# A change to a kernel

A Trainium2 kernel in raw Bass. Each change is traced through the code before it is run; then its result is given, and at the end why.

## The inputs

From the reference program:

~~~python
D_MODEL = 2048
BATCH = 1
SEQ = 256
DEPTH = 1
DN_HEADS = 16
DN_DK = 128
DN_DV = 128
DN_CONV = 4
DN_CHUNK = 64
DN_QK = DN_HEADS * DN_DK
DN_V = DN_HEADS * DN_DV
DA_HEADS = 16
DA_HEAD_DIM = 64
DA_V_DIM = 2 * DA_HEAD_DIM
DA_QK = DA_HEADS * 2 * DA_HEAD_DIM
DA_V = DA_HEADS * DA_V_DIM
Q_BLOCK = 128
D_FF = -(-8 * D_MODEL // (3 * 256)) * 256
DEEPNORM_ALPHA = (2 * DEPTH) ** 0.25
DEEPNORM_BETA = (8 * DEPTH) ** -0.25
LN_EPS = 1e-5
RMS_EPS = 1e-6
IN_SIZES = (DN_QK, DN_QK, DN_V, DN_V, DN_HEADS, DN_HEADS, DA_QK, DA_QK, DA_V, D_MODEL, D_MODEL)
D_IN = sum(IN_SIZES)
kernel_name = 'hybrid_gdn_diffattn_alibi_deepnorm'
_drawn_inputs = setup_inputs
def setup_inputs(seed: int = 0) -> dict:
    key = jax.random.key(seed)
    ks = jax.random.split(key, 16)
    f32 = jnp.float32
    bounds = _partition_bounds()
    def dense(k, shape, fan_in, gain=1.0):
        return jax.random.normal(k, shape, f32) * (gain * fan_in ** -0.5)
    col_scale = np.ones((D_IN,), np.float32)
    col_scale[bounds[2]:bounds[3]] = DEEPNORM_BETA
    col_scale[bounds[8]:bounds[9]] = DEEPNORM_BETA
    x = jax.random.normal(ks[0], (BATCH, SEQ, D_MODEL), f32)
    w_in = dense(ks[1], (DEPTH, D_MODEL, D_IN), D_MODEL) * jnp.asarray(col_scale)
    conv_w = dense(ks[2], (DEPTH, DN_CONV, 2 * DN_QK + DN_V), DN_CONV)
    a_log = jnp.log(jax.random.uniform(ks[3], (DEPTH, DN_HEADS), f32, 1.0, 16.0))
    dt = jnp.exp(jax.random.uniform(ks[4], (DEPTH, DN_HEADS), f32, math.log(1e-3), math.log(1e-1)))
    dt_bias = dt + jnp.log(-jnp.expm1(-dt))
    dn_norm_w = 1.0 + 0.02 * jax.random.normal(ks[5], (DEPTH, DN_DV), f32)
    da_lambda = 0.1 * jax.random.normal(ks[6], (DEPTH, 4, DA_HEAD_DIM), f32)
    da_norm_w = 1.0 + 0.02 * jax.random.normal(ks[7], (DEPTH, DA_V_DIM), f32)
    w_branch_a = dense(ks[8], (DEPTH, DN_V, D_MODEL), DN_V, DEEPNORM_BETA)
    w_branch_b = dense(ks[9], (DEPTH, DA_V, D_MODEL), DA_V, DEEPNORM_BETA)
    w_out = dense(ks[10], (DEPTH, D_MODEL, D_MODEL), D_MODEL, DEEPNORM_BETA)
    ln_g = 1.0 + 0.02 * jax.random.normal(ks[11], (DEPTH, 2, D_MODEL), f32)
    ln_b = 0.02 * jax.random.normal(ks[12], (DEPTH, 2, D_MODEL), f32)
    w_gate = dense(ks[13], (DEPTH, D_MODEL, D_FF), D_MODEL, DEEPNORM_BETA)
    w_up = dense(ks[14], (DEPTH, D_MODEL, D_FF), D_MODEL, DEEPNORM_BETA)
    w_down = dense(ks[15], (DEPTH, D_FF, D_MODEL), D_FF, DEEPNORM_BETA)
    return {'x': x, 'w_in': w_in, 'conv_w': conv_w, 'a_log': a_log, 'dt_bias': dt_bias,
            'dn_norm_w': dn_norm_w, 'da_lambda': da_lambda, 'da_norm_w': da_norm_w,
            'w_branch_a': w_branch_a, 'w_branch_b': w_branch_b, 'w_out': w_out,
            'ln_g': ln_g, 'ln_b': ln_b, 'w_gate': w_gate, 'w_up': w_up, 'w_down': w_down}
def setup_inputs(seed=0):
    import zlib
    import numpy as np
    out = dict(_drawn_inputs(seed))
    spreads = {}
    factors = {'a_log': 3.048, 'dn_norm_w': 8.0, 'da_lambda': 3.354, 'da_norm_w': 8.0}
    for name, (base, spread) in spreads.items():
        noise = np.random.default_rng([zlib.crc32(name.encode()), seed]).standard_normal(out[name].shape)
        drawn = base * np.exp(spread * noise) if base else spread * noise
        out[name] = __import__('jax').numpy.asarray(drawn.astype(out[name].dtype))
    for name, factor in factors.items():
        out[name] = (out[name] * factor).astype(out[name].dtype)
    return out
~~~

## The kernel

This version passes the check below. Parts that the changes do not touch are left out, as marked.

~~~python
import math
from contextlib import ExitStack
import numpy as np
import concourse.bass as bass
from concourse import mybir
F32 = mybir.dt.float32
I32 = mybir.dt.int32
F32R = mybir.dt.float32r
ALU = mybir.AluOpType
ACT = mybir.ActivationFunctionType
X = mybir.AxisListType.X
P = 128
D = 2048
SEQ = 256
TOK = SEQ // P
KC = D // P
HEADS = 16
HB = 4
NB = HEADS // HB
CH = 64
SB = 32
CONV = 4
D_FF = -(-8 * D // (3 * 256)) * 256
NG = 512
# ... lines 25 to 32 left out
CONV_LINKS, BUILD_LINKS, SCAN_LINKS, DA_LINKS = 12, 13, 7, 25
OT_SLOTS = (12, 14)
OT_TURN = {11: 3, 12: 4, 14: 2, 18: 1, 20: 3, 21: 3}
OT_HI = 29
V_TURN = {21: 1, 22: 3, 23: 3, 27: 3, 28: 2, 29: 2, 30: 1, 31: 1}
TURN = range(1, 7)
TURN_HI = 8
# ... lines 40 to 46 stand in the diff
TPG = KC // TK
RING = 4
AHEAD = 3
ALPHA = 2.0 ** 0.25
LAMBDA_INIT = 0.8 - 0.6 * math.exp(0.0)
LN_EPS = 1e-5
RMS_EPS = 1e-6
# ... lines 54 to 63 left out
CONST = {}
_at = 0
for _n, _w in [("ident", P), ("after", P), ("same", P), ("upto", CH), ("eye", CH), ("incl", CH),
               ("pairs", CH), ("level", LEVELS * CH), ("negdist", 3 * P), ("slopes", HEADS)]:
    CONST[_n] = (_at, _at + _w)
    _at += _w
NCONST = _at
PARAM = {}
_at = 0
for _n, _w in [("conv", NB * 3 * HB * CONV), ("dnw", P), ("daw", P), ("dt", HEADS), ("alog", HEADS)]:
# ... lines 74 to 80 stand in the diff
NDS = 56
def build(nc, xT, xrow, weights, w_ab, consts, early, params, lam_in, ln_in, out):
    ctx = ExitStack()
    def sb(name, shape, dt=F32):
        return ctx.enter_context(nc.sbuf_tensor(name, shape, dt))
    def sem(name):
        return ctx.enter_context(nc.semaphore(name))
    with ctx:
        act_x = sb("act_x", [P, 2, KC, SEQ], F32R)
        act_a = sb("act_a", [P, 2, KC, SEQ], F32R)
        dn = ExitStack()
        def tmp(name, shape):
            return dn.enter_context(nc.sbuf_tensor(name, shape, F32))
        cT = tmp("cT", [P, 3, HB, SEQ])
        decm = tmp("decm", [P, 8, P])
        AT = tmp("AT", [P, 8, P])
        QKT = tmp("QKT", [P, 8, P])
        TTf = tmp("TTf", [P, 8, P])
        T = tmp("T", [P, 8, CH])
        Pm = tmp("Pm", [P, 8, CH])
        Tc = tmp("Tc", [P, 8, SB])
        TTc = tmp("TTc", [P, 8, SB])
        Pc = tmp("Pc", [P, 8, SB])
        masks = tmp("masks", [P, 7, SB])
        vr = tmp("vr", [P, 2, HB, P])
        ktail = tmp("ktail", [P, HB, P])
        vn = tmp("vn", [P, 2, HB, P])
# ... lines 108 to 115 stand in the diff
        y = gates[:, 0]
        lnp = gates[:, 1]
        raw = sb("raw", [P, RING, TK, NG])
        whi = sb("whi", [P, RING, TK, NG], F32R)
        wlo = sb("wlo", [P, RING, TK, NG], F32R)
        cst = sb("cst", [P, NCONST])
# ... lines 122 to 131 stand in the diff
        g_all = sb("g_all", [P, TOK * HEADS])
        pz = sb("pz", [P, 4, TOK * HEADS])
        lnst = sb("lnst", [P, TOK, 4, 6])
        lnmv = sb("lnmv", [P, TOK, 2])
        hraw = sb("hraw", [P, TOK, NG])
        qT = sb("qT", [P, HB, SEQ])
        kT = sb("kT", [P, HB, SEQ])
        vda = sb("vda", [P, TOK, NG])
        soft = sb("soft", [P, 9 * P])
# ... lines 141 to 148 left out
        B = [ctx.enter_context(nc.psum_tensor(f"B{i}", [P, NG], F32)) for i in range(4)]
        def c(name):
            a, b = CONST[name]
            return cst[:, a:b]
# ... lines 153 to 155 left out
        ident = c("ident")
        B4 = [b[:, :].rearrange("p (h d) -> p h d", h=HB) for b in B]
# ... lines 158 to 161 left out
        def bc(ap, n):
            return ap.unsqueeze(2).broadcast_to([P, ap.shape[1], n])
        def rep(ap, m):
            return ap.unsqueeze(1).broadcast_to([P, m, ap.shape[1]])
        def d_(name):
            a, b = DS[name]
            return dsm[:, a:b]
        def by_body(ap):
            return ap.rearrange("p (j h) -> p j h", h=HB)
        def flat(ap):
            return ap.rearrange("p a b -> p (a b)")
        def units(buf):
            return buf[:, :, :, :].rearrange("p t h d -> p (t h) d")
        xt4 = [cT[:, 0], cT[:, 1], cT[:, 2], flat(units(vn)).rearrange("p (h s) -> p h s", h=HB)]
        xres = [b[:, :, :].rearrange("p h s -> p (h s)").rearrange("p (t n) -> p t n", t=TOK) for b in (qT, kT)]
# ... lines 177 to 182 stand in the diff
        vr8, vn8, od8 = units(vr), units(vn), units(od)
        zs8 = zs[:, :, :].rearrange("p t n -> p (t n)").rearrange("p (i d) -> p i d", d=P)
        def ring(r):
            return whi[:, r], wlo[:, r]
        def stay(i):
            return [flat(act_b[:, f, 4 * i:4 * i + 4, :]).rearrange("p (k n) -> p k n", k=TK) for f in range(2)]
# ... lines 189 to 195 left out
        raw_full = [sem(f"raw_full{i}") for i in range(RING)]
        hi_done = sem("hi_done")
        lo_done = sem("lo_done")
        tile_used = sem("tile_used")
        evac = [sem("evac_even"), sem("evac_odd")]
        xt_full = [sem(f"xt_full{i}") for i in range(len(XP))]
        half_full = [sem(f"half_full{i}") for i in range(HALVED)]
        ab_full = sem("ab_full")
        first_hi = sem("first_hi")
# ... lines 205 to 210 stand in the diff
        xres_used = sem("xres_used")
        out_full = sem("out_full")
# ... lines 213 to 221 stand in the diff
            dve_qkT pe_s dve_s1 dve_mx act_exp dve_pd pe_pT act_pT pe_pv act_oss dve_oh2 pe_oT2
            act_oT2 dve_oT2 dve_m pe_mT dve_turn act_mT dve_mT dve_qs pool_rs dve_ss pool_rinv dve_os pool_os pool_chain conv_chain build_chain scan_chain da_chain gain_chain""".split()
        N = {n: sem(n) for n in once + counted}
        class Chain:
            def __init__(self, eng, sm_, base=0):
                self.eng, self.sem, self.base, self.n = eng, sm_, base, 0
            def mark(self, ins):
                self.n += 1
                ins.then_inc(self.sem, 1)
                return self.base + self.n
            def until(self, count):
                self.eng.wait_ge(self.sem, count)
# ... lines 234 to 261 left out
        def _(sp):
# ... lines 263 to 275 left out
            sp.dma_start(w_first, w_ab.rearrange("p (k c) -> p k c", c=2 * HEADS)).then_inc(ab_full, 16)
# ... lines 277 to 288 left out
            sp.dma_start(vda[:, 0, 0:4 * CH], lam_in).then_inc(const_full, 16)
# ... lines 290 to 292 left out
            sp.wait_ge(N["dve_oT2"], 1 + HEADS)
# ... lines 294 to 307 left out
            at = out_m + 6
            with sp.Fori(at, total // RING) as m:
                later(m)
            sp.wait_ge(N["dve_x1"], 8)
            sp.dma_start(lnp, ln_in[1]).then_inc(ln_full, 16)
            for i in range(8):
                t, cq = divmod(i, 4)
                sp.wait_ge(N["dve_x1"], 8 + i + 1)
# ... lines 316 to 319 left out
        def _(pe):
            def mm(o, l, r, start=True, stop=True):
                return nc.tensor.matmul(o, l, r, start=start, stop=stop)
# ... lines 323 to 363 left out
            def prologue(s):
# ... lines 365 to 377 left out
                if s == 5:
                    pe.wait_ge(const_full, 48)
                    pe.wait_ge(N["act_abT"], 1)
                    pe.wait_ge(N["dve_two"], 1)
                    for t in range(TOK):
                        last = mm(B[1][:, 32 * t:32 * t + 32], oh[0:4 * HEADS, t, :], pz[0:4 * HEADS, 3, :])
                    last.then_inc(N["pe_abT"], 1)
# ... lines 385 to 391 stand in the diff
                need = {4: 4, 6: 5}
                if s in need:
                    pe.wait_ge(x_hi, need[s])
                    pe.wait_ge(x_lo, need[s])
            def turn_conv(j, kind, half):
                pe.wait_ge(evac[[0, 1, 0][kind]], 2 * j + [1, 1, 2][kind])
                pe.wait_ge(N["dve_conv"], 1 + 6 * j + 2 * kind + (0 if kind == 0 else half))
                if kind == half == 0 and not isinstance(j, int):
                    pe.wait_ge(N["act_sqq"], 1 + j)
                for i in range(2):
                    for t in range(TOK):
                        h = 2 * half + i
                        last = nc.tensor.transpose(conv_bank(kind, half)[:, i * SEQ + t * P:i * SEQ + (t + 1) * P],
                                                   hraw[:, t, h * P:(h + 1) * P], ident)
                last.then_inc(N["pe_conv"], 1)
            def dn_conv(j, s):
                for kind, slots in enumerate(CONV_SLOTS):
                    for half in range(2):
                        if s == (slots[0] if kind == 0 else slots[half]):
                            turn_conv(j, kind, half)
            def waits_end():
                pe.sem_inc(N["pe_passed"], 1)
# ... lines 414 to 432 stand in the diff
                    last.then_inc(N["pe_ktok"], 1)
                if s == 14:
                    pe.wait_ge(N["act_sqk"], 1 + 2 * j + 2)
                    pe.wait_ge(N["dve_ktail"], 1 + j + 1)
                    for t in range(TOK):
                        for h in range(HB):
                            kc = cT[:, 0, h, t * P:(t + 1) * P]
                            last = mm(B4[2 + t][:, h, :], kc, kc)
                    last.then_inc(N["pe_kk"], 1)
                if 17 <= s < 17 + 2 * ROUNDS:
                    r, odd = divmod(s - 17, 2)
                    if not odd:
                        pe.wait_ge(N["dve_t"], 1 + (ROUNDS + 1) * j + r + 1)
# ... lines 446 to 454 left out
                        last.then_inc(N["pe_p"], 1)
                    else:
                        pe.wait_ge(N["dve_p"], 1 + ROUNDS * j + r + 1)
# ... lines 458 to 467 left out
                        last.then_inc(N["pe_t"], 1)
                if s == 27:
                    pe.wait_ge(N["dve_t"], 1 + (ROUNDS + 1) * (j + 1))
                    pe.wait_ge(N["act_tt"], 1 + j + 1)
# ... lines 472 to 483 left out
                if s == 28:
                    pe.wait_ge(N["act_silu"], 1 + 3 * j + 3)
# ... lines 486 to 489 left out
            def dn_scan(j, s, alone=False):
# ... lines 491 to 496 left out
                if s == 1:
                    pe.wait_ge(N["dve_vn"], 1 + 2 * j + 1)
                    pe.wait_ge(N["dve_qk"], 1 + 2 * j + 2)
# ... lines 500 to 598 left out
            def first_up(n, g):
                pe.wait_ge(evac[0], g)
                for t in range(TOK):
                    for f in range(TPG):
                        if f % 2 == 0:
                            pe.wait_ge(N["dve_x1T"], 4 * t + f // 2 + 1)
# ... lines 605 to 618 left out
            pe.wait_ge(N["dve_oT2"], 1 + HEADS)
            g0 = 4 * NB + 2
# ... lines 621 to 626 left out
            def turn_x1(t, cq):
                i = 4 * t + cq
                pe.wait_ge(N["act_xn"], i + 1)
                if i >= 4:
                    pe.wait_ge(N["act_x1f"], i - 3)
# ... lines 632 to 634 left out
                last.then_inc(N["pe_x1T"], 1)
            for i in range(4):
                pe.wait_ge(evac[i % 2], g0 + NB + i // 2)
# ... lines 638 to 644 left out
                else:
# ... lines 646 to 648 left out
                    end.then_inc(N["pe_y"], 1)
# ... lines 650 to 656 left out
            def down(piece, n, g, tiles, buf, cnt, place):
                pe.wait_ge(N["dve_mT"], 1 + cnt - 1)
                for i in range(4):
                    pe.wait_ge(evac[i % 2], g + i // 2)
                    if piece == 2 and i == 3:
                        for t in range(TOK):
                            for q in range(tiles):
# ... lines 664 to 667 left out
                                elif q == tiles - 1:
                                    end.then_inc(N["pe_y"], 1)
# ... lines 670 to 678 left out
        def _(act):
            def copy(o, i, scale=1.0):
                return nc.scalar.activation(o, i, ACT.Copy, scale=scale)
            def split(n, s):
                if isinstance(n, int) and n + s + AHEAD >= N_TILES:
                    return
                rounds, r = divmod(s + AHEAD, RING)
                act.wait_ge(raw_full[r], (16 // RING) * n + 16 * (rounds + 1))
                act.wait_ge(tile_used, n + s)
                copy(whi[:, r], raw[:, r]).then_inc(hi_done, 1)
            def split_to(m, used, at):
                act.wait_ge(raw_full[m % RING], 16 * (m // RING + 1))
                act.wait_ge(tile_used, used)
                copy(at[0], raw[:, m % RING]).then_inc(hi_done, 1)
            def x_in(i):
                a, b = XP[i]
                act.wait_ge(xt_full[i], 16)
                copy(act_x[:, 0, a:b, :], xt(a, b)).then_inc(x_hi, 1)
            def w_in(i):
                if i < HALVED:
                    act.wait_ge(half_full[i], 16)
                    copy(whi[:, i, 0], raw[:, i, 0]).then_inc(first_hi, 1)
                    act.wait_ge(raw_full[i], 16)
                    copy(whi[:, i, 1], raw[:, i, 1]).then_inc(hi_done, 1)
                else:
                    act.wait_ge(raw_full[i], 16)
                    copy(whi[:, i], raw[:, i]).then_inc(hi_done, 1)
# ... lines 706 to 709 left out
            def prologue(s):
                if s == 0:
                    x_in(4)
                    act.wait_ge(ab_full, 16)
                    copy(w_ab2[:, :, 0:2 * HEADS], w_first).then_inc(N["act_ab2"], 1)
                if s == 5:
# ... lines 716 to 727 left out
                    last.then_inc(N["act_beta"], 1)
                    act.wait_ge(N["dve_lam"], 1)
                    nc.scalar.activation(lam[:, :], lam[:, :], ACT.Exp).then_inc(N["act_lam"], 1)
                    act.wait_ge(x_lo, len(XP))
                if s == 9:
                    act.wait_ge(N["pe_sc0"], 1)
                    for t in range(TOK):
                        for f, at in (("eg", 0), ("tail", 32)):
                            a0 = SC[f][0] + 4 * t
                            last = nc.scalar.activation(scal[:, :, a0:a0 + 4],
# ... lines 738 to 747 stand in the diff
                last.then_inc(evac[pair], 1)
            def dn_evac(n, i, j):
                act.wait_ge(tile_used, n)
                if i < 3:
                    act.wait_ge(N["pe_conv"], 1 + 6 * j + 2 * i)
                    rows_out(i % 2, lambda t: hraw[:, t, :])
# ... lines 754 to 756 left out
            def dn_conv(j, s):
                for kind, slots in enumerate(CONV_SLOTS):
                    if s in slots:
# ... lines 760 to 764 left out
                        for i in range(2):
                            h = 2 * half + i
                            last = nc.scalar.activation(cT[:, kind, h, :], conv_bank(kind, half)[:, i * SEQ:(i + 1) * SEQ], ACT.Copy,
                                                        scale=cw[:, kind, h, CONV - 1:CONV])
                        last.then_inc(N["act_tap"], 1)
                    if s == slots[1] + 1:
# ... lines 771 to 792 stand in the diff
                    for t in range(TOK):
                        for h in range(HB):
                            i = HB * t + h
                            last = nc.scalar.activation(QKT[:, i, :], B4[3 - 2 * t][:, h, :], ACT.Square,
                                                        accum_out=d_("ss")[:, i:i + 1])
                        last.then_inc(N["act_sqk"], 1)
                if s == 25:
                    act.wait_ge(N["dve_t"], 1 + (ROUNDS + 1) * j + ROUNDS)
# ... lines 801 to 806 left out
                    last.then_inc(N["act_tt"], 1)
                if s == 27:
                    act.wait_ge(N["dve_t"], 1 + (ROUNDS + 1) * (j + 1))
                    act.wait_ge(N["act_tt"], 1 + j + 1)
# ... lines 811 to 813 left out
                    copy(Pm[0:CH, HB:8, :], B8[1][0:CH, HB:8, :]).then_inc(N["act_p21"], 1)
                if s == 28:
                    act.wait_ge(N["pe_x21"], 1 + j + 1)
                    copy(TTf[0:CH, 0:HB, CH:P], B8[2][0:CH, 0:HB, :], -1.0)
                    copy(TTf[0:CH, HB:8, CH:P], B8[1][0:CH, 0:HB, :], -1.0).then_inc(N["act_x21"], 1)
            def dn_scan(j, s, alone=False):
                if s == 1:
                    act.wait_ge(N["pe_so"], 1 + 2 * j + 1)
                    copy(S[:, :, :], B4[2]).then_inc(N["act_s"], 1)
                    act.wait_ge(N["pe_so"], 1 + 2 * j + 2)
                    act.wait_ge(N["dve_od"], 1 + j)
                    copy(od[:, 0], B4[3]).then_inc(N["act_o0"], 1)
                if s == 5:
                    act.wait_ge(N["dve_o1"], 1 + j + 1)
                    nc.scalar.activation(QKT[:, :, :], od8, ACT.Square).then_inc(N["act_osq"], 1)
# ... lines 829 to 832 left out
                if alone and s - 1 in OT_SLOTS:
                    t = OT_SLOTS.index(s - 1)
                    act.wait_ge(N["pe_oT"], 1 + t + 1)
                    copy(hi(act_a, HB * j, HB, t * P, (t + 1) * P), B4[2 + t]).then_inc(N["act_oT"], 1)
                if not alone and s == OT_HI:
                    act.wait_ge(N["dve_od"], 1 + j + 1)
                    copy(hi(act_a, HB * j, HB), qT[:, :, :]).then_inc(N["act_oT"], 2)
# ... lines 840 to 866 left out
            def da_mix(j, s):
                for h, s0 in enumerate(HEAD_SLOTS):
                    if s == s0 + 1:
                        act.wait_ge(N["dve_mx"], 1 + HB * j + h + 1)
                        for r, (a, b) in enumerate([(0, P), (P, 3 * P)]):
                            for m in range(2):
                                i = 2 * r + m
                                last = nc.scalar.activation(pr[:, m, a:b], pr[:, m, a:b], ACT.Exp,
                                                            bias=sm[:, 28 + i:29 + i], accum_out=sm[:, 32 + i:33 + i])
                        last.then_inc(N["act_exp"], 1)
                for h, s0 in enumerate(HEAD_SLOTS):
# ... lines 878 to 883 left out
                    if s == s0 + 4:
                        act.wait_ge(N["pe_pT"], 1 + HB * j + h + 1)
                        act.wait_ge(N["pe_pv"], 1 + HB * j + h)
                        copy(pT[:, :], B[0][:, 0:3 * P]).then_inc(N["act_pT"], 1)
                    if s == OT2_SLOTS[h]:
                        act.wait_ge(N["pe_oT2"], 1 + HB * j + h + 1)
                        copy(hi(act_b, HB * j + h, 1), B[0][:, 0:SEQ].unsqueeze(1)).then_inc(N["act_oT2"], 1)
# ... lines 891 to 898 left out
            def gates_late(s):
                if 24 <= s < 30:
# ... lines 901 to 905 left out
                    nc.scalar.activation(g, g, ACT.Sigmoid).then_inc(N["act_sig"], 1)
            body(N_GB, gb_evac, [lambda s: da_mix(NB - 1, s), gates_late])
            def turn_rows(n, place):
                buf, k = place
                act.wait_ge(N["pe_mT"], 1 + n + 1)
                for t in range(TOK):
                    copy(hi(buf, k, 4, t * P, (t + 1) * P), B4[t]).then_inc(N["act_mT"], 1)
            def split_turned(n, place):
                act.wait_ge(N["dve_turn"], 1 + n + 1)
                copy(hi(*place, 4), turned).then_inc(N["act_mT"], 2)
# ... lines 916 to 923 left out
            def normalize(i, t, cq):
                act.wait_ge(N["act_var"], TOK * i + t + 1)
                yv = y[:, t, cq * NG:(cq + 1) * NG]
                nc.scalar.activation(yv, yv, ACT.Identity, bias=sm[:, 60 + t:61 + t], scale=sm[:, 58 + t:59 + t]
                                     ).then_inc(N["act_xn"], 1)
            def gain_x1(t, cq):
                i = 4 * t + cq
                act.wait_ge(N["pe_x1T"], i + 1)
                if i == 0:
                    act.wait_ge(N["dve_lnT"], 1)
                if i >= 4:
                    act.wait_ge(N["dve_x1T"], i - 3)
                for q in range(4):
                    k = 4 * cq + q
                    last = nc.scalar.activation(xf[i % 4][:, q, :], B4[i % 4][:, q, :], ACT.Identity,
                                                bias=lnT[:, KC + k:KC + k + 1], scale=lnT[:, k:k + 1])
                last.then_inc(N["act_x1f"], 1)
            def round_x1(t, cq):
                i = 4 * t + cq
                act.wait_ge(N["act_x1f"], i + 1)
                copy(act_a[:, 0, 4 * cq:4 * cq + 4, t * P:(t + 1) * P], xf[i % 4]).then_inc(N["act_x1T"], 1)
# ... lines 945 to 980 left out
            def up(n, g, cnt, place, cq=None):
                first = isinstance(n, int) and n == N_FFN
                for s in range(TPG - 1 if first else 0, 2 * TPG):
# ... lines 984 to 987 left out
                    if s == TPG - 1:
                        act.wait_ge(tile_used, n + TPG)
                        act.wait_ge(N["dve_m"], 1 + cnt)
                        if first:
                            act.wait_ge(N["dve_x1T"], 8)
# ... lines 993 to 1008 left out
            for t in range(TOK):
                act.wait_ge(N["dve_var"], t + 1)
                nc.scalar.activation(sm[:, 58 + t:59 + t], sm[:, 56 + t:57 + t], ACT.Sqrt).then_inc(N["act_root"], 1)
        @block.gpsimd
        def _(pool):
# ... lines 1014 to 1016 left out
            ch = Chain(pool, N["pool_chain"], 1)
# ... lines 1018 to 1027 left out
            for j in range(NB + 1):
                if j > 0:
                    pool.wait_ge(N["dve_qs"], 1 + j)
                    root(d_("rs"), d_("qs")).then_inc(N["pool_rs"], 1)
                if j < NB:
                    pool.wait_ge(N["dve_ss"], 1 + j + 1)
                    ch(root(d_("rk"), d_("ss")))
                    G.tensor_tensor(d_("rinv"), d_("rk"), d_("ss"), ALU.mult).then_inc(N["pool_rinv"], 1)
# ... lines 1036 to 1039 left out
        def _(dve):
            V = nc.vector
            def tt(o, a, b, op):
                return V.tensor_tensor(o, a, b, op)
            def ts(o, a, s1, op0, s2=None, op1=None):
                if op1 is None:
                    return V.tensor_scalar(o, a, s1, None, op0)
                return V.tensor_scalar(o, a, s1, s2, op0, op1)
            def stt(o, a, s, b, op0, op1):
                return V.scalar_tensor_tensor(out=o, in0=a, scalar=s, in1=b, op0=op0, op1=op1)
            def seed(o, x):
                return ts(o.bitcast(I32), x.bitcast(I32), -0.5, ALU.mult, float(0x5F3759DF), ALU.add)
            def split(n, s):
                if isinstance(n, int) and n + s + AHEAD >= N_TILES:
                    return
                r = (s + AHEAD) % RING
                dve.wait_ge(hi_done, n + s + AHEAD + 1)
                dve.wait_ge(tile_used, n + s)
                tt(wlo[:, r], raw[:, r], whi[:, r], ALU.subtract).then_inc(lo_done, 1)
            def split_to(m, used, at):
                dve.wait_ge(hi_done, m + 1)
                dve.wait_ge(tile_used, used)
                tt(at[1], raw[:, m % RING], at[0], ALU.subtract).then_inc(lo_done, 1)
            pro = Chain(dve, N["pro_chain"])
# ... lines 1064 to 1066 left out
            def x_in(i):
                a, b = XP[i]
                dve.wait_ge(x_hi, i + 1)
                tt(act_x[:, 1, a:b, :], xt(a, b), act_x[:, 0, a:b, :], ALU.subtract).then_inc(x_lo, 1)
            def w_in(i):
                if i < HALVED:
                    dve.wait_ge(first_hi, i + 1)
                    tt(wlo[:, i, 0], raw[:, i, 0], whi[:, i, 0], ALU.subtract).then_inc(first_lo, 1)
                    dve.wait_ge(hi_done, i + 1)
                    tt(wlo[:, i, 1], raw[:, i, 1], whi[:, i, 1], ALU.subtract).then_inc(lo_done, 1)
                else:
                    dve.wait_ge(hi_done, i + 1)
                    tt(wlo[:, i], raw[:, i], whi[:, i], ALU.subtract).then_inc(lo_done, 1)
# ... lines 1080 to 1083 left out
            def prologue(s):
# ... lines 1085 to 1093 left out
                if s == 11:
                    m0, e0 = CONST["pairs"][0], CONST["eye"][0]
                    for q in range(4):
                        a, f = slice(q * SB, (q + 1) * SB), q % 2 * SB
                        V.tensor_copy(masks[a, 0:6, :], cst[a, m0:m0 + 6 * CH].rearrange("p (m c) -> p m c", c=CH)
                                      [:, :, f:f + SB])
                        V.tensor_copy(masks[a, 6, :], cst[a, e0 + f:e0 + f + SB])
                if s == 4:
                    a0 = CONST["negdist"][0]
# ... lines 1103 to 1109 stand in the diff
                                    ).then_inc(N["dve_lam"], 1)
                if s == 5:
                    dve.wait_ge(const_full, 48)
                    dve.wait_ge(N["pe_abT"], 1)
                    for t in range(TOK):
                        pro(tt(pz[:, 0, t * HEADS:(t + 1) * HEADS], B[1][:, 32 * t + HEADS:32 * t + 2 * HEADS], par[:, slice(*PARAM["dt"])],
                               ALU.add))
                    stt(pz[:, 1, :], pz[:, 0, :], -1.0, pz[:, 0, :], ALU.mult, ALU.max).then_inc(N["dve_sc0"], 1)
# ... lines 1118 to 1122 left out
                    pro(tt(r2, r, r, ALU.mult))
                    pro(ts(e, r2, 2.0 / 17, ALU.mult))
                    for k in range(7, 0, -1):
                        pro(stt(e, e, 2.0 / (2 * k + 1), r2, ALU.add, ALU.mult))
                    pro(stt(e, e, 2.0, r, ALU.add, ALU.mult))
                    pro(stt(e, pz[:, 0, :], 0.0, e, ALU.max, ALU.add))
                    for t in range(TOK):
                        a = slice(t * HEADS, (t + 1) * HEADS)
# ... lines 1131 to 1157 stand in the diff
                    a0 = PARAM["conv"][0]
                    V.tensor_copy(cw[:, :, :, :].rearrange("p k h c -> p (k h c)").unsqueeze(1),
                                  par[:, a0:a0 + NB * 48].rearrange("p (j c) -> p j c", j=NB)
                                  [:, bass.ds(j, 1), :]).then_inc(N["dve_cw"], 1)
                for kind, slots in enumerate(CONV_SLOTS):
                    if s not in slots:
                        continue
# ... lines 1165 to 1181 left out
            def v_scaled(j, t):
                tt(vr[:, t], flat(kT[:, :, :]).rearrange("p (h t c) -> p t h c", h=HB, t=TOK)[:, t],
                   bc(d_("rinv")[:, HB * t:HB * (t + 1)], P), ALU.mult).then_inc(N["dve_v"], 1)
            def dn_build(j, s, ch):
# ... lines 1186 to 1189 left out
                if s == 13:
                    dve.wait_ge(N["act_sqk"], 1 + 2 * j + 1)
                    tt(ktail[:, :, :], B4[3], bc(s_("tail")[:, 0:HB], P), ALU.mult).then_inc(N["dve_ktail"], 1)
                    dve.wait_ge(N["act_sqk"], 1 + 2 * j + 2)
                    ch(ts(d_("ss"), d_("ss"), RMS_EPS, ALU.add))
                    ch(V.reciprocal(d_("e"), d_("ss")))
                    ch(tt(d_("e"), d_("e"), s_("beta"), ALU.mult))
                    seed(d_("rk"), d_("ss")).then_inc(N["dve_ss"], 1)
                if s == 14:
                    dve.wait_ge(N["act_decay"], 1 + j + 1)
                    dve.wait_ge(N["pe_p21"], 1 + j)
                    ch(tt(AT[:, :, :], decm[:, :, :], bc(d_("e"), P), ALU.mult))
                if s == 15:
                    dve.wait_ge(N["pe_kk"], 1 + j + 1)
                    for t in range(TOK):
                        last = tt(AT[:, 4 * t:4 * t + 4, :], B4[2 + t], AT[:, 4 * t:4 * t + 4, :], ALU.mult)
                    last.then_inc(N["dve_at"], 1)
                    dve.wait_ge(N["dve_at"], 1 + j + 1)
                    for q in range(4):
                        a = slice(q * SB, (q + 1) * SB)
                        last = tt(TTc[a], AT[a, :, a], rep(masks[:, 0, :], 8)[a], ALU.mult)
                    ch(last)
                    ch(tt(TTc[:, :, :], rep(masks[:, 6, :], 8), TTc[:, :, :], ALU.subtract))
                    V.transpose(flat(Tc[:, :, :]), flat(TTc[:, :, :])).then_inc(N["dve_t"], 1)
                if 17 <= s < 17 + 2 * ROUNDS:
                    r, odd = divmod(s - 17, 2)
                    if not odd:
                        dve.wait_ge(N["pe_p"], 1 + ROUNDS * j + r + 1)
                        if r < ROUNDS - 1:
                            tt(Pc[:, :, :], C8[1], rep(masks[:, r + 2, :], 8), ALU.mult).then_inc(N["dve_p"], 1)
                        else:
                            V.tensor_copy(Pc[:, :, :], C8[1]).then_inc(N["dve_p"], 1)
                    else:
                        dve.wait_ge(N["pe_t"], 1 + ROUNDS * j + r + 1)
                        if r < ROUNDS - 1:
                            ch(tt(TTc[:, :, :], TTc[:, :, :], C8[2], ALU.subtract))
                            V.transpose(flat(Tc[:, :, :]), flat(TTc[:, :, :])).then_inc(N["dve_t"], 1)
                        else:
                            for q in (0, 2):
                                a, b = (slice((q + o) * SB, (q + o + 1) * SB) for o in range(2))
                                ins = ts(TTf[a, :, b], C8[2][a], -1.0, ALU.mult)
                            ch(ins)
                            V.transpose(T[SB:CH, :, 0:SB], TTf[0:SB, :, SB:CH]).then_inc(N["dve_t"], 1)
                if s == 25:
                    ch(tt(decm[:, :, :], decm[:, :, :], rep(c("same"), 8), ALU.mult))
                if s in V_TURN:
                    at = sum(n for k, n in V_TURN.items() if k < s)
                    if at == 0:
                        dve.wait_ge(N["act_silu"], 1 + 3 * j + 2)
                    for i in range(at, at + V_TURN[s]):
                        a, b = divmod(i, 4)
                        ins = V.transpose(heads_of(kT)[b * SB:(b + 1) * SB, :, :, a, :],
                                          tokens_of(cT[:, 1])[a * SB:(a + 1) * SB, :, :, b, :])
                    if i == 15:
# ... lines 1244 to 1247 left out
                if s in (28, 29):
                    t = s - 28
                    dve.wait_ge(N["pe_kq"], 1 + 2 * j + t + 1)
                    tt(QKT[:, 4 * t:4 * t + 4, :], B4[3 * t], decm[:, 4 * t:4 * t + 4, :], ALU.mult
                       ).then_inc(N["dve_qk"], 1)
# ... lines 1253 to 1257 left out
            def dn_scan(j, s, ch, alone=False):
                if s == 0:
                    v_scaled(j, 1)
                if s in (0, 3):
                    t = s // 3
                    dve.wait_ge(N["pe_z"], 1 + 2 * j + t + 1)
                    tt(vn[:, t], B4[1 + t], bc(d_("e")[:, HB * t:HB * (t + 1)], P), ALU.mult).then_inc(N["dve_vn"], 1)
                if s == 2:
                    dve.wait_ge(N["pe_ks"], 1 + j + 1)
                    eg = bc(s_("eg")[:, HB:2 * HB], P)
                    ch(tt(vn[:, 1], B4[1], eg, ALU.mult))
                    tt(vr[:, 1], vr[:, 1], vn[:, 1], ALU.subtract)
                    tt(od[:, 1], B4[0], eg, ALU.mult).then_inc(N["dve_r"], 1)
# ... lines 1271 to 1274 left out
                if s == 4:
                    dve.wait_ge(N["pe_o1"], 1 + j + 1)
                    tt(od[:, 1], od[:, 1], B4[3], ALU.add).then_inc(N["dve_o1"], 1)
                if s == 6:
# ... lines 1279 to 1285 left out
                    seed(d_("rs"), d_("qs")).then_inc(N["dve_qs"], 1)
# ... lines 1287 to 1291 left out
                if not alone and s == OT_HI + 1:
                    dve.wait_ge(N["act_oT"], 1 + 2 * j + 2)
                    tt(lo(act_a, HB * j, HB), qT[:, :, :], hi(act_a, HB * j, HB), ALU.subtract).then_inc(N["dve_oT"], 2)
                if alone and s - 1 in OT_SLOTS:
                    t = OT_SLOTS.index(s - 1)
                    dve.wait_ge(N["act_oT"], 1 + 2 * j + t + 1)
                    tt(lo(act_a, HB * j, HB, t * P, (t + 1) * P), B4[2 + t],
                       hi(act_a, HB * j, HB, t * P, (t + 1) * P), ALU.subtract).then_inc(N["dve_oT"], 1)
            def od_turns(j, s):
                if s in OT_TURN:
                    at = sum(n for k, n in OT_TURN.items() if k < s)
# ... lines 1303 to 1315 left out
            def chained(name, base, fn, j, links, slots=BODY, **more):
                ch = Chain(dve, N[name], 1 + base)
# ... lines 1318 to 1327 left out
            def da_mix(j, s, ch):
                if s == 0:
                    a0 = CONST["slopes"][0]
                    ch(V.tensor_copy(sm[:, 44:48].unsqueeze(1), cst[:, a0:a0 + HEADS].rearrange(
                        "p (j h) -> p j h", j=NB)[:, bass.ds(j, 1), :]))
                for h, s0 in enumerate(HEAD_SLOTS):
                    if s == s0:
# ... lines 1335 to 1343 left out
                        ts(sm[:, 28:32], sm[:, 24:28], -1.0, ALU.mult).then_inc(N["dve_mx"], 1)
# ... lines 1345 to 1371 left out
            def da_turns(j, s, first):
                for which, slots in enumerate(DA_TURN_FIRST if first else DA_TURN):
                    if s not in slots:
                        continue
                    at = sum(n for k, n in slots.items() if k < s)
# ... lines 1377 to 1398 left out
            def turn_blocks(cnt, s, place):
# ... lines 1400 to 1402 left out
                if s in TURN:
                    at = 3 * (s - TURN[0])
# ... lines 1405 to 1410 left out
                if s == TURN_HI + 1:
                    dve.wait_ge(N["act_mT"], 1 + 2 * cnt + 2)
                    tt(lo(*place, 4), turned, hi(*place, 4), ALU.subtract).then_inc(N["dve_mT"], 1)
# ... lines 1414 to 1432 left out
            dve.wait_ge(N["act_sig"], 6)
# ... lines 1434 to 1436 left out
            for g in range(3):
                for q in range(TPG):
# ... lines 1439 to 1445 left out
                    if s == 3:
# ... lines 1447 to 1449 left out
                        ins.then_inc(N["dve_lnT"], 1)
# ... lines 1451 to 1473 left out
            def shift(t):
                stt(sm[:, 60 + t:61 + t], lnmv[:, t, 0:1], -1.0, sm[:, 58 + t:59 + t], ALU.mult, ALU.mult
                    ).then_inc(N["act_var"], 1)
            def finish(t):
                def centre(cq):
# ... lines 1479 to 1482 left out
                ts(x, lnmv[:, t, 1:2], LN_EPS, ALU.add).then_inc(N["dve_var"], 1)
                centre(0)
                centre(1)
                dve.wait_ge(N["act_root"], t + 1)
                dve.wait_ge(N["dve_var"], t + 1)
# ... lines 1488 to 1496 left out
                for cq in range(4):
                    a = slice(cq * NG, (cq + 1) * NG)
                    stt(y[:, t, a], y[:, t, a], o, lnp[:, 1, a], ALU.mult, ALU.add).then_inc(N["dve_x1"], 1)
            def split_x1(t, cq):
                i = 4 * t + cq
                dve.wait_ge(N["act_x1T"], i + 1)
                tt(act_a[:, 1, 4 * cq:4 * cq + 4, t * P:(t + 1) * P], xf[i % 4],
                   act_a[:, 0, 4 * cq:4 * cq + 4, t * P:(t + 1) * P], ALU.subtract).then_inc(N["dve_x1T"], 1)
# ... lines 1505 to 1516 left out
            dve.wait_ge(N["pe_y"], 1)
# ... lines 1518 to 1544 left out
            def up(n, g, cnt, place, cq=None):
                first = isinstance(n, int) and n == N_FFN
                for s in range(TPG + 1 if first else 0, 2 * TPG):
# ... lines 1548 to 1550 left out
                    if cq is not None and s in GAIN:
                        t, a = GAIN.index(s), bass.ds(NG * cq, NG)
                        dve.wait_ge(ln_full, 64)
                        dve.wait_ge(N["pe_x1T"], 8)
                        tt(y[:, t, a], y[:, t, a], lnp[:, 0, a], ALU.mult).then_inc(N["gain_chain"], 1)
                        dve.wait_ge(N["gain_chain"], 1 + TOK * cq + t + 1)
                        tt(y[:, t, a], y[:, t, a], lnp[:, 1, a], ALU.add).then_inc(N["dve_x1"], 1)
# ... lines 1558 to 1566 left out
            def down_half(piece, n, g, i, tiles, cnt, place):
                for e in range(2):
# ... lines 1569 to 1573 left out
                    if piece == i == e == 0:
                        dve.wait_ge(N["dve_x1"], 8)
# ... lines 1576 to 1619 left out
def _constants():
    i = np.arange(P)
    same = (i[:, None] // CH == i[None, :] // CH)
# ... lines 1623 to 1650 left out
def kernel(**inputs):
# ... lines 1652 to 1657 left out
    at = {"q": 0, "k": qkv, "v": 2 * qkv, "z": 3 * qkv}
# ... lines 1659 to 1709 left out
~~~

## The check

Each version is built for the chip and then run in the instruction-level simulator with its race detector on. The run must end, and the outputs must be finite and agree with the reference within bounds. A version can fail by a data race, a semaphore race, a deadlock, NaN or inf, wrong values, a read of memory that it has not written, or a refusal by the build. The simulator fills memory that was never written with NaN and refuses most reads of bytes that still belong to an earlier tile.

## Change 1, to the kernel above

~~~diff
--- before.py
+++ after.py
@@ -40,7 +40,7 @@
 GAIN = (11, 13)
 XP = [(0, 2), (2, 4), (4, 8), (8, 12), (12, 16)]
 HALVED = 2
-ROWS = range(2, 6)
+DECAY = range(4, 8)
 WARM = 2
 LATE_LO = 4
 ROUNDS = 5
@@ -74,7 +74,7 @@
     PARAM[_n] = (_at, _at + _w)
     _at += _w
 NPARAM = _at
-SC = {"beta": (0, 8), "eg": (8, 16), "tail": (16, 24), "g": (24, 32), "glo": (32, 40)}
+SC = {"beta": (0, 8), "eg": (8, 16), "tail": (16, 24), "gc": (24, 32)}
 NSC = 40
 NCUR = 24
 DS = {"e": (0, 8), "rinv": (8, 16), "rk": (16, 24), "ss": (24, 32), "qs": (32, 40), "os": (40, 48), "rs": (48, 56)}
@@ -108,8 +108,6 @@
         od = tmp("od", [P, 2, HB, P])
         S = tmp("S", [P, HB, P])
         zs = tmp("zs", [P, 2, NG])
-        g_hi, g_lo = (dn.enter_context(nc.sbuf_tensor(n, [P, 8, P], F32R)) for n in ("g_hi", "g_lo"))
-        g_r = dn.enter_context(nc.sbuf_tensor("g_r", [P, TOK * HEADS], F32R))
         dn.close()
         act_b = sb("act_b", [P, 2, KC, SEQ], F32R)
         gates = sb("gates", [P, 2, TOK, D])
@@ -122,10 +120,9 @@
         par = sb("par", [P, NPARAM])
         scal = sb("scal", [P, NB, NSC])
         cur = sb("cur", [P, NCUR])
-        gcur = sb("gcur", [P, NSC - NCUR])
+        gcur = sb("gcur", [P, 8])
         cw = sb("cw", [P, 3, HB, CONV])
         sm = sb("sm", [P, 72])
-        after_r = sb("after_r", [P, P], F32R)
         dsm = sb("dsm", [P, NDS])
         half = sb("half", [P, 8])
         lam = sb("lam", [P, 2])
@@ -177,6 +174,8 @@
         w_first = flat(AT[:, :, :])[:, 0:NG].rearrange("p (k c) -> p k c", c=2 * HEADS)
         w_ab2 = act_a[:, 0, 0:4, :].rearrange("p a b -> p (a b)").rearrange("p (k c) -> p k c", c=4 * HEADS)
         warm = flat(TTf[:, :, :])
+        centre, sums = (flat(QKT[:, :, :])[:, i * P:(i + 1) * P] for i in range(2))
+        sums_out = nc.dram_tensor("sums_out", (NB, 8 * P), F32).ap()
         def xt(a, b):
             return xt4[a // 4][:, a % 4:a % 4 + b - a, :]
         xf = [b[:, t, :].rearrange("p (q s) -> p q s", q=4) for b in (hraw, vda) for t in range(TOK)]
@@ -205,6 +204,8 @@
         first_lo = sem("first_lo")
         zeros = sem("zeros")
         const_full = sem("const_full")
+        sums_kept = sem("sums_kept")
+        sums_full = sem("sums_full")
         ln_full = sem("ln_full")
         lnT_full = sem("lnT_full")
         xres_full = [sem("xres_full0"), sem("xres_full1")]
@@ -213,9 +214,9 @@
         x_hi = sem("x_hi")
         x_lo = sem("x_lo")
         once = """pe_passed pe_ab pe_abT act_ab2 dve_ab2 act_abT dve_two pe_sc0 act_pro dve_pro dve_sc0 act_tot dve_lam act_lam
-            dve_lnT dve_x1 pe_x1T act_x1f act_x1T dve_x1T pe_y act_beta act_glo act_var dve_var act_root act_sig act_xn pro_chain ln_chain""".split()
+            dve_lnT dve_x1 pe_x1T act_x1f act_x1T dve_x1T pe_y act_beta act_gc pe_gT act_gT act_var dve_var act_root act_sig act_xn pro_chain ln_chain""".split()
         counted = """pe_conv dve_conv act_silu dve_cw act_tap
-            dve_g rows pe_dt act_decay pe_ktok act_sqk dve_ktail pe_kk dve_at dve_t act_tt pe_p dve_p pe_t
+            dve_g act_past act_decay pe_ktok act_sqk dve_ktail pe_kk dve_at dve_t act_tt pe_p dve_p pe_t
             pe_p21 act_p21 pe_x21 act_x21 dve_vT dve_v pe_kq dve_qk
             pe_z dve_vn pe_so act_s act_o0 pe_ks dve_r pe_o1 dve_o1 pe_qtok act_osq act_sqq
             dve_oh dve_od pe_oT act_oT dve_oT
@@ -385,7 +386,11 @@
                 if s == 8:
                     pe.wait_ge(N["dve_pro"], 1)
                     mm(B[3][:, 0:32], c("same"), g_all[:, :])
-                    mm(B[3][:, 32:64], c("after"), g_all[:, :]).then_inc(N["pe_sc0"], 1)
+                    mm(B[3][:, 32:64], c("after"), g_all[:, :])
+                    mm(B[3][:, 64:96], centre, g_all[:, :]).then_inc(N["pe_sc0"], 1)
+                if s == 9:
+                    pe.wait_ge(N["act_gc"], 1)
+                    nc.tensor.transpose(B[3][0:SB, P:2 * P], pz[:, 1, :], ident).then_inc(N["pe_gT"], 1)
                 if s == 12:
                     pe.wait_ge(N["act_tot"], 1)
             def x_ready(s):
@@ -414,19 +419,10 @@
             def sub(q):
                 return slice(q * SB, (q + 1) * SB)
             def dn_build(j, s):
-                if s == 12:
-                    pe.wait_ge(N["rows"], 1 + j + 1)
-                    if isinstance(j, int):
-                        pe.wait_ge(N["act_glo"], 1)
+                if s == 13:
+                    pe.wait_ge(N["act_silu"], 1 + 3 * j + 1)
                     pe.wait_ge(N["dve_conv"], 1 + 6 * j + 2)
                     pe.wait_ge(N["act_sqq"], 1 + j)
-                    for t in range(TOK):
-                        mm(B[1 + t][:, :], after_r[:, :], flat(g_hi[:, 4 * t:4 * t + 4, :]), True, False)
-                        last = mm(B[1 + t][:, :], after_r[:, :], flat(g_lo[:, 4 * t:4 * t + 4, :]), False, True)
-                    last.then_inc(N["pe_dt"], 1)
-                if s == 13:
-                    pe.wait_ge(N["act_silu"], 1 + 3 * j + 1)
-                    pe.wait_ge(N["act_decay"], 1 + j + 1)
                     for t in range(TOK):
                         for h in range(HB):
                             last = nc.tensor.transpose(B4[3 - 2 * t][:, h, :], cT[:, 0, h, t * P:(t + 1) * P], ident)
@@ -738,10 +734,24 @@
                                                         B[3][:, at + HEADS * t:at + HEADS * t + HEADS]
                                                         .rearrange("p (j h) -> p j h", h=HB), ACT.Exp)
                     last.then_inc(N["act_tot"], 1)
-                    act.wait_ge(N["dve_g"], 2)
-                    for i in range(8):
-                        last = nc.scalar.activation(g_lo[:, i, :], c("same"), ACT.Copy, scale=gcur[:, 8 + i:9 + i])
-                    last.then_inc(N["act_glo"], 1)
+                    for t in range(TOK):
+                        by_t = B[3][:, 64 + HEADS * t:64 + HEADS * (t + 1)].rearrange("p (j h) -> p j h", h=HB)
+                        a0 = SC["gc"][0] + 4 * t
+                        copy(scal[:, :, a0:a0 + 4], by_t)
+                        last = copy(pz[:, 1, :].rearrange("p (j t h) -> p j t h", j=NB, t=TOK)[:, :, t, :], by_t)
+                    last.then_inc(N["act_gc"], 1)
+                if s == 10:
+                    act.wait_ge(N["pe_gT"], 1)
+                    copy(sums[0:SB, :], B[3][0:SB, P:2 * P]).then_inc(N["act_gT"], 1)
+                    act.wait_ge(N["act_gT"], 1)
+                    act.dma_start(sums_out.rearrange("j (i c) -> (j i) c", c=P), sums[0:SB, :]).then_inc(sums_kept, 16)
+                if s == 11:
+                    act.wait_ge(sums_kept, 16)
+                    sums_in(0)
+            def sums_in(j):
+                act.wait_ge(N["dve_qk"], 1 + 2 * j)
+                act.dma_start(flat(decm[:, :, :]), sums_out[bass.ds(j, 1)].rearrange("o c -> (o c)").partition_broadcast(P)
+                              ).then_inc(sums_full, 16)
             def rows_out(pair, dst, func=ACT.Copy, scale=1.0):
                 for t in range(TOK):
                     last = nc.scalar.activation(dst(t), pg[pair][t][:, :], func, scale=scale)
@@ -771,22 +781,20 @@
                         act.wait_ge(N["dve_conv"], 1 + 6 * j + 2 * kind + 2)
                         nc.scalar.activation(cT[:, kind], cT[:, kind], ACT.Silu).then_inc(N["act_silu"], 1)
             def dn_build(j, s):
-                if s in ROWS and not isinstance(j, int):
-                    per = 16 // len(ROWS)
-                    if s == ROWS[0]:
+                if s == 0 and not isinstance(j, int):
+                    sums_in(j)
+                if s in (DECAY if not isinstance(j, int) else (13,)):
+                    per = 8 if isinstance(j, int) else 8 // len(DECAY)
+                    at = 0 if isinstance(j, int) else per * (s - DECAY[0])
+                    if at == 0:
+                        act.wait_ge(sums_full, 16 * (j + 1))
                         act.wait_ge(N["dve_g"], 1 + j + 1)
-                        act.wait_ge(N["pe_dt"], 1 + j)
-                    for i in range(per * (s - ROWS[0]), per * (s - ROWS[0] + 1)):
-                        last = nc.scalar.activation((g_hi if i < 8 else g_lo)[:, i % 8, :], c("same"), ACT.Copy,
-                                                    scale=gcur[:, i:i + 1])
-                    if s == ROWS[-1]:
-                        last.then_inc(N["rows"], 1)
-                if s == 12:
-                    act.wait_ge(N["pe_dt"], 1 + j + 1)
-                    act.wait_ge(N["dve_qk"], 1 + 2 * j)
-                    for t in range(TOK):
-                        last = nc.scalar.activation(decm[:, 4 * t:4 * t + 4, :], B4[1 + t], ACT.Exp)
-                    last.then_inc(N["act_decay"], 1)
+                    for i in range(at, at + per):
+                        last = nc.scalar.activation(decm[:, i, :], decm[:, i, :], ACT.Relu, bias=gcur[:, i:i + 1], scale=-1.0)
+                    if at + per == 8:
+                        last.then_inc(N["act_past"], 1)
+                        act.wait_ge(N["act_past"], 1 + j + 1)
+                        nc.scalar.activation(decm[:, :, :], decm[:, :, :], ACT.Exp, scale=-1.0).then_inc(N["act_decay"], 1)
                 if s == 13:
                     act.wait_ge(N["pe_ktok"], 1 + j + 1)
                     act.wait_ge(N["dve_oh"], 1 + 2 * j)
@@ -1103,7 +1111,7 @@
                     pro(ts(c("same"), cst[:, a0:a0 + P], -1e9, ALU.is_ge))
                     pro(tt(c("after"), c("same"), ident, ALU.subtract))
                     pro(ts(c("same"), c("after"), -1.0, ALU.mult, 1.0, ALU.add))
-                    V.tensor_copy(after_r[:, :], c("after"))
+                    pro(ts(centre, c("same"), c("same")[:, CH - 1:CH], ALU.subtract))
                     lv = vda[:, 0, 0:4 * CH].rearrange("p (a b d) -> p a b d", a=2, b=2)
                     pro(tt(vda[:, 1, 0:2 * CH].rearrange("p (a d) -> p a d", a=2), lv[:, :, 0, :], lv[:, :, 1, :], ALU.mult))
                     V.tensor_reduce(lam[:, :], vda[:, 1, 0:2 * CH].rearrange("p (a d) -> p a d", a=2), X, ALU.add
@@ -1131,27 +1139,19 @@
                         pro(stt(g_all[:, a], e[:, a], -1.0, pz[:, 3, 0:HEADS], ALU.mult, ALU.mult))
                     dve.wait_ge(N["act_lam"], 1)
                     ts(lam[:, 0:1], lam[:, 0:1], lam[:, 1:2], ALU.subtract, LAMBDA_INIT, ALU.add).then_inc(N["dve_pro"], 1)
-                    for t in range(TOK):
-                        g0, l0 = (SC[n][0] + 4 * t for n in ("g", "glo"))
-                        a = slice(t * HEADS, (t + 1) * HEADS)
-                        pro(V.tensor_copy(g_r[:, a], g_all[:, a]))
-                        V.tensor_copy(scal[:, :, g0:g0 + 4], by_body(g_r[:, a]))
-                        pro(tt(scal[:, :, l0:l0 + 4], by_body(g_all[:, a]), by_body(g_r[:, a]), ALU.subtract))
-                    g_next(0)
                 if s == 6:
                     dve.wait_ge(N["act_beta"], 1)
                     beta = scal[:, :, slice(*SC["beta"])]
                     pro(ts(beta, beta, 1.0, ALU.add))
                     pro(V.reciprocal(beta, beta))
-                if s == 9:
-                    dve.wait_ge(N["dve_g"], 2)
-                    tt(g_hi[:, :, :], rep(c("same"), 8), bc(gcur[:, 0:8], P), ALU.mult).then_inc(N["rows"], 1)
+                if s == 10:
+                    dve.wait_ge(N["act_gc"], 1)
+                    g_next(0)
                 if s == 12:
-                    dve.wait_ge(N["act_glo"], 1)
                     dve.wait_ge(N["act_tot"], 1)
             def g_next(j):
-                dve.wait_ge(N["rows"], 1 + j)
-                V.tensor_copy(gcur[:, :].unsqueeze(1), scal[:, bass.ds(j, 1), NCUR:NSC]).then_inc(N["dve_g"], 1)
+                dve.wait_ge(N["act_decay"], 1 + j)
+                V.tensor_copy(gcur[:, :].unsqueeze(1), scal[:, bass.ds(j, 1), NCUR:NCUR + 8]).then_inc(N["dve_g"], 1)
             def dn_conv(j, s):
                 if s == 4:
                     dve.wait_ge(N["act_tap"], 1 + 6 * j)
~~~

### Trace

1. The hunks, in order.
- `ROWS` becomes `DECAY = range(4, 8)`.
- `SC` gains `gc` at columns 24:32 in place of `g` and `glo`.
- `g_hi`, `g_lo`, `g_r` and `after_r` are removed, and `gcur` shrinks to [P, 8].
- `centre` and `sums` alias `QKT[:, 0]` and `QKT[:, 1]`. DRAM `sums_out` (4, 1024) is new.
- Semaphores: `sums_kept`, `sums_full`, `act_gc`, `pe_gT`, `act_gT` and `act_past` are added. `act_glo`, `rows` and `pe_dt` go.
- PE prologue: a third matmul into `B[3][:, 64:96]` at s=8, and a transpose of `pz[:, 1]` into `B[3][0:32, 128:256]` at s=9.
- PE `dn_build`: the s=12 matmuls go, two of their waits move to s=13, and the `act_decay` wait goes.
- ACT prologue: copies out of `B[3]`, a store to `sums_out`, and a broadcast load into `decm`.
- ACT `dn_build`: Relu and Exp in place on `decm`.
- DVE: writes `centre` at s=4, moves `g_next(0)` to s=10, and `g_next` waits on `act_decay`.

2. Who writes `centre` before PE reads it? DVE at s=4: `pro(ts(centre, c("same"), c("same")[:, CH - 1:CH], ALU.subtract))`. PE reads it at s=8 after `pe.wait_ge(N["dve_pro"], 1)`. That increment sits on a DVE instruction at s=5, behind later `pro(...)` links. The body of `Chain.__call__` is left out, but `ch(...)` is used throughout for read-after-write, so the write is marked and waited. The next write of `QKT[:, 0]` is ACT's Square at s=13, behind `pe_ktok`, which follows the matmul. Operands are fp32 SBUF with an fp32 pointer scalar, which is legal.

3. `B[3]` between engines. PE writes columns 0:96 and increments `pe_sc0` on the last matmul. The Trainium skill, "TensorE: Matmul & The Clock Gate", states that matmuls start and end in program order, so one increment covers all three. Each has `start=True`, which clears bits and leaves data. ACT reads columns 0:96 after `pe_sc0`, and `act_gc` rides on the last copy. PE's transpose waits `act_gc >= 1`. ACT reads columns 128:256 after `pe_gT`.

4. Is ACT's s=10 read of `B[3]` finished before PE writes that bank again? `pe.wait_ge(N["act_tot"], 1)` at s=12 covers only the Exp reads. The next printed write is `B4[3 - 2 * t]` at s=13, t=0, j=0, behind `act_silu >= 1 + 3j + 1 = 2`. That Silu is issued after the s=10 copy if its conv slot is later than 10, and ACT itself waits `act_gT >= 1` right after the copy. `CONV_SLOTS` and `conv_bank` are left out.

5. Overwrite of `pz[:, 1, :]` by ACT at s=9. DVE wrote it at s=5 and used it in the softplus chain. `dve_pro` comes after that chain, PE waits for it, and ACT waits `pe_sc0`. The chain dve_pro → pe_sc0 → ACT orders it. Both t halves are written, so all 32 columns hold data before the transpose.

6. The DRAM round trip. `sums[0:32]` is written, `act_gT` is waited, and the store increments `sums_kept` by 16. At s=11 `act.wait_ge(sums_kept, 16)` precedes the load. The same wait finishes the DMA read of `QKT[0:32, 1]` before the s=13 Square overwrites it. Row (j, i) with i = 4t + h matches the `(j t h)` order of `pz[:, 1]`, so `decm[p, i, c]` = gc of token c. `gcur[p, i]` = `scal[p, j, 24 + i]` = gc of token p.

7. `sums_full` counts. Load j raises it to 16(j+1), and ACT waits `16 * (j + 1)`: 16, 32, 48, 64. Load j+1 is issued only after ACT has passed wait j, so one load is in flight at a time and no wait can be met by another load's increments.

8. Write-after-read on `decm`. `sums_in(j)` waits `dve_qk >= 1 + 2j`. Counted semaphores start at 1, so j=1 needs 3, which is both multiplies of body 0 at s=28 and s=29. Those are the last `decm` reads, after the s=14 read and the s=25 mask. For j=3 the value is 7. For j=0 the value 1 passes at once and `decm` has no printed earlier user. `dve_qk` comes from the previous body, so the wait at s=0 forms no cycle.

9. `gcur` handoff. `g_next(0)` waits `act_gc`, then `act_decay >= 1`, and raises `dve_g` to 2, which ACT needs for j=0. `g_next(1)` needs `act_decay >= 2`, raised by ACT at s=13 of body 0. The call site of `g_next(j+1)` is left out. It formerly waited `rows`, produced at s=9 for j=0. If the call stood before DVE work that ACT needs by s=13, a cycle would form. The printed lines show none, since ACT's decay block precedes `act.wait_ge(N["pe_ktok"], ...)`. For j≥1 the decay ends at s=7.

10. In-place Relu and Exp. With j=0, per=8 and at=0. With j≥1, per=2 and at runs 0, 2, 4, 6, and at s=7 `at + per == 8`. `act_past` is on the last Relu and is waited at 1+j+1 before the Exp reads all eight slices. DVE at s=14 waits `act_decay >= 1 + j + 1`. The order is closed on both sides.

11. Removed waits. `act_decay` at PE s=13 guarded ACT's reads of `B4[1]` and `B4[2]`, which no longer exist. The `dve_conv` and `act_sqq` guards for the `B[1]` write now stand at s=13. `B[3]` at s=13 keeps `act_silu`. `B[2]` is first written at s=14 behind `act_sqk`, which follows `pe_ktok`, so it inherits both guards. DVE's `act_glo` wait went with `g_lo`.

12. Values. The start of s=4 is left out. After the printed lines, `same` is 1 − `after`, an inclusive triangle, so `same`ᵀ·g is the running sum. `centre` subtracts each row's column 63, which gives the running sum minus its value at token 63. The result is exp(−relu(gc[p] − gc[c])), which is exp(gc[c] − gc[p]) for c after p and 1 otherwise, as in the old product form. It lies in (0, 1], so no inf arises, even if exp underflows to 0.

13. Precision. `a_log` times 3.048 gives A up to 16^3.048 ≈ 4700. With softplus near 0.1 to 1, a step is hundreds to thousands and the centred sum reaches about 1e5, where one fp32 step is 0.008. The old code summed only the steps between p and c. The new code subtracts two large sums. In a head with typical steps of hundreds, a pair has visible decay only when a step is unusually small, and the diagonal is exactly 0 since both operands are copies of one PSUM value. A head with steps near 1 has sums under about 100 and an error near 1e-5. A reference built on a cumulative sum carries similar rounding. The bounds are not printed.

14. Weighing. No unordered access, miscount or illegal operand follows from the printed lines, and SBUF use shrinks. The riskiest new access is the broadcast DMA into `decm`, closed by `act.wait_ge(N["dve_qk"], 1 + 2 * j)` and `act.wait_ge(sums_full, 16 * (j + 1))`. The remaining risks are, in order, a `B[3]` conflict around s=9 to s=12 (step 4), cancellation (step 13) and the `g_next` position (step 9). Each depends on unprinted lines or bounds. The version is expected to pass.

Verdict before the run: it passes the check (chance of passing: 60 in 100).

### Result

The version passed the check. It also gave the right result on a Trainium2 chip.

## Why change 1 passed

A near version produced NaN or inf:

~~~text
NonfiniteError: dt.float32@decm_set+128:[[1024, 128], [1, 128]]_acted has 7990 nonfinite elements, 48.76708984375%
~~~

From that version to this one:

~~~diff
--- before.py
+++ after.py
@@ -217,5 +217,5 @@
             dve_lnT dve_x1 pe_x1T act_x1f act_x1T dve_x1T pe_y act_beta act_gc pe_gT act_gT act_var dve_var act_root act_sig act_xn pro_chain ln_chain""".split()
         counted = """pe_conv dve_conv act_silu dve_cw act_tap
-            dve_g act_decay pe_ktok act_sqk dve_ktail pe_kk dve_at dve_t act_tt pe_p dve_p pe_t
+            dve_g act_past act_decay pe_ktok act_sqk dve_ktail pe_kk dve_at dve_t act_tt pe_p dve_p pe_t
             pe_p21 act_p21 pe_x21 act_x21 dve_vT dve_v pe_kq dve_qk
             pe_z dve_vn pe_so act_s act_o0 pe_ks dve_r pe_o1 dve_o1 pe_qtok act_osq act_sqq
@@ -738,5 +738,5 @@
                         by_t = B[3][:, 64 + HEADS * t:64 + HEADS * (t + 1)].rearrange("p (j h) -> p j h", h=HB)
                         a0 = SC["gc"][0] + 4 * t
-                        copy(scal[:, :, a0:a0 + 4], by_t, -1.0)
+                        copy(scal[:, :, a0:a0 + 4], by_t)
                         last = copy(pz[:, 1, :].rearrange("p (j t h) -> p j t h", j=NB, t=TOK)[:, :, t, :], by_t)
                     last.then_inc(N["act_gc"], 1)
@@ -791,7 +791,9 @@
                         act.wait_ge(N["dve_g"], 1 + j + 1)
                     for i in range(at, at + per):
-                        last = nc.scalar.activation(decm[:, i, :], decm[:, i, :], ACT.Exp, bias=gcur[:, i:i + 1])
+                        last = nc.scalar.activation(decm[:, i, :], decm[:, i, :], ACT.Relu, bias=gcur[:, i:i + 1], scale=-1.0)
                     if at + per == 8:
-                        last.then_inc(N["act_decay"], 1)
+                        last.then_inc(N["act_past"], 1)
+                        act.wait_ge(N["act_past"], 1 + j + 1)
+                        nc.scalar.activation(decm[:, :, :], decm[:, :, :], ACT.Exp, scale=-1.0).then_inc(N["act_decay"], 1)
                 if s == 13:
                     act.wait_ge(N["pe_ktok"], 1 + j + 1)
@@ -1197,5 +1199,5 @@
                     dve.wait_ge(N["act_decay"], 1 + j + 1)
                     dve.wait_ge(N["pe_p21"], 1 + j)
-                    ch(stt(AT[:, :, :], decm[:, :, :], 1.0, bc(d_("e"), P), ALU.min, ALU.mult))
+                    ch(tt(AT[:, :, :], decm[:, :, :], bc(d_("e"), P), ALU.mult))
                 if s == 15:
                     dve.wait_ge(N["pe_kk"], 1 + j + 1)
@@ -1230,5 +1232,5 @@
                             V.transpose(T[SB:CH, :, 0:SB], TTf[0:SB, :, SB:CH]).then_inc(N["dve_t"], 1)
                 if s == 25:
-                    ch(stt(decm[:, :, :], decm[:, :, :], 1.0, rep(c("same"), 8), ALU.min, ALU.mult))
+                    ch(tt(decm[:, :, :], decm[:, :, :], rep(c("same"), 8), ALU.mult))
                 if s in V_TURN:
                     at = sum(n for k, n in V_TURN.items() if k < s)
~~~

The most fragile place was the exponent. After `sums_in`, `decm[p, i, c]` holds gc of token c, and `gcur[p, i]` holds gc of token p. The difference gc[c] − gc[p] is at most 0 on the wanted side of the diagonal and positive on the other, because every g is negative. With `a_log` scaled by 3.048 it can far exceed 88.7, where fp32 exp overflows.

The near version negated `gcur`, ran `ACT.Exp, bias=gcur[:, i:i + 1]` over the full tile, and clamped later with `ALU.min` on DVE. The message names `decm_set+128`, slice i=1: 7990 of 128 × 128 = 16384 elements. One strict triangle holds 8128, so likely almost all of the unwanted side overflowed.

The deciding rule comes from the message: the simulator stops at a nonfinite activation result even when a clamp follows. Whether the `min` would have cleared the inf on the chip is not run.

This version clamps first. `ACT.Relu, bias=gcur[:, i:i + 1], scale=-1.0` gives relu(gc[p] − gc[c]), and `ACT.Exp, scale=-1.0` sees only arguments at most 0. The result is at most 1, so the `min` is dropped. `act.wait_ge(N["act_past"], 1 + j + 1)` orders the Exp after the in-place Relu writes.

The trace in hindsight. Steps 10 and 12 decided it: the `act_past` wait and the Relu bound before Exp. Step 14 did not rank overflow as the main risk.

Step 12, "It lies in (0, 1]": the range is [0, 1], as its own clause on underflow grants.

Step 12, "The start of s=4 is left out": the block of s=4 that builds `same` is printed. The line `a0 = CONST["negdist"][0]` is followed directly by the lines in the diff; the content of `negdist` in `_constants` is left out.

Step 13, "softplus near 0.1 to 1": `dt_bias` inverts softplus at `dt`, so the median is 1e-3 to 1e-1.

Step 11 omits that the removed `act_decay` wait also carried `dve_qk` to PE; `sums_in` followed by `act_silu` now likely carries it.

Steps 2, 4, 5, 8, 9, 11 and 12 rested partly on left-out lines. The result settles the `B[3]` conflict, the `g_next` cycle and the cancellation for these inputs.

To carry over. When a masked matmul that fed `Exp` is replaced by a difference of running sums over the full tile, check the sign and size of the exponent on the side that the mask used to zero. Check that the clamp comes before the `Exp`.
